# A change to a kernel

A Trainium2 kernel in Tile. Each change is traced through the code before it is run; then its result is given, and at the end why.

## The inputs

From the reference program:

~~~python
D_MODEL = 1024
BATCH = 1
SEQ = 512
DEPTH = 2
N_A = DEPTH // 2
N_B = DEPTH - N_A
MEM_LEN = 256
MEM_HEADS = 4
MEM_HEAD_DIM = D_MODEL // 8
MEM_WIDTH = MEM_HEADS * MEM_HEAD_DIM
CONV_DIM = D_MODEL
CONV_WIDTH = 3
FOX_HEADS = 8
FOX_HEAD_DIM = D_MODEL // FOX_HEADS
FOX_WIDTH = FOX_HEADS * FOX_HEAD_DIM
D_FF = ((8 * D_MODEL // 3 + 255) // 256) * 256
Q_BLOCK = 128
RMS_EPS = 1e-6
NEG_INF = float(np.finfo(np.float32).min)
kernel_name = 'yoco_shortconv_fox_macaron_memory'
_drawn_inputs = setup_inputs
def setup_inputs(seed: int = 0) -> dict:
    key = jax.random.key(seed)
    ks = jax.random.split(key, 20)
    f32 = jnp.float32
    def w(k, shape, fan_in):
        return jax.random.normal(k, shape, f32) * (fan_in ** -0.5)
    def gain(k, shape):
        return 1.0 + 0.02 * jax.random.normal(k, shape, f32)
    a_in_cols = 3 * CONV_DIM + MEM_WIDTH
    b_in_cols = FOX_WIDTH + MEM_WIDTH
    return {
        'x': jax.random.normal(ks[0], (BATCH, SEQ, D_MODEL), f32),
        'mem': jax.random.normal(ks[1], (BATCH, MEM_LEN, D_MODEL), f32),
        'ffn_norm': gain(ks[2], (DEPTH, 2, D_MODEL)),
        'ffn_w_gate_up': w(ks[3], (DEPTH, 2, D_MODEL, 2 * D_FF), D_MODEL),
        'ffn_w_down': w(ks[4], (DEPTH, 2, D_FF, D_MODEL), D_FF),
        'mix_norm': gain(ks[5], (DEPTH, D_MODEL)),
        'mem_norm': gain(ks[6], (D_MODEL,)),
        'mem_w_kv': w(ks[7], (DEPTH, D_MODEL, 2 * MEM_WIDTH), D_MODEL),
        'a_w_in': w(ks[8], (N_A, D_MODEL, a_in_cols), D_MODEL),
        'a_conv_w': w(ks[9], (N_A, CONV_WIDTH, CONV_DIM), CONV_WIDTH),
        'a_w_out': w(ks[10], (N_A, CONV_DIM + MEM_WIDTH, D_MODEL), CONV_DIM + MEM_WIDTH),
        'kv_norm': gain(ks[11], (D_MODEL,)),
        'w_kvf': w(ks[12], (D_MODEL, 2 * FOX_WIDTH + FOX_HEADS), D_MODEL),
        'b_f': jax.random.uniform(ks[13], (FOX_HEADS,), f32, minval=1.0, maxval=6.0),
        'b_w_q': w(ks[14], (N_B, D_MODEL, b_in_cols), D_MODEL),
        'b_w_out': w(ks[15], (N_B, FOX_WIDTH + MEM_WIDTH, D_MODEL), FOX_WIDTH + MEM_WIDTH),
        'final_norm': gain(ks[16], (D_MODEL,)),
    }
def setup_inputs(seed=0):
    import zlib
    import numpy as np
    out = dict(_drawn_inputs(seed))
    spreads = {}
    factors = {'ffn_norm': 3.481, 'mem_norm': 8.0, 'kv_norm': 8.0, 'final_norm': 2.856}
    for name, (base, spread) in spreads.items():
        noise = np.random.default_rng([zlib.crc32(name.encode()), seed]).standard_normal(out[name].shape)
        drawn = base * np.exp(spread * noise) if base else spread * noise
        out[name] = __import__('jax').numpy.asarray(drawn.astype(out[name].dtype))
    for name, factor in factors.items():
        out[name] = (out[name] * factor).astype(out[name].dtype)
    return out
~~~

## The kernel

This version passes the check below. Parts that the changes do not touch are left out, as marked.

~~~python
# ... lines 1 to 4 stand in the diff
from concourse import mybir
from concourse._compat import with_exitstack
F32 = mybir.dt.float32
F32R = mybir.dt.float32r
AF = mybir.ActivationFunctionType
ALU = mybir.AluOpType
AX = mybir.AxisListType
PSUM = bass.MemoryType.PSUM
P = 128
T = 512
D = 1024
KD = D // P
FF = 2816
NF = FF // P
# ... lines 19 to 25 stand in the diff
TB = T // P
EPS = 1e-6
SCALE = P**-0.5
NEG = -(2.0**126)
# ... lines 30 to 40 stand in the diff
            self.units.append(({"ap": ap[:, at : at + w], "step": step}, None))
# ... lines 42 to 52 stand in the diff
        if q is None:
            ap, step = item["ap"], item["step"]
            w = ap.shape[1]
            item["raw"] = self.tile("wr")
            for a in range(0, w, step):
# ... lines 58 to 89 stand in the diff
        item, q = self.units[i]
        self.load_to(i + 1)
# ... lines 92 to 101 stand in the diff
            yield (
                self.nc.scalar.activation(hi[:, c], raw[:, c], AF.Copy),
                self.nc.vector.tensor_tensor(
# ... lines 105 to 110 stand in the diff
        while self.split < min(len(self.units), i + 1 + ahead):
# ... lines 112 to 118 stand in the diff
    nc = tc.nc
    cpool = ctx.enter_context(tc.tile_pool(name="cpool", bufs=1))
    wpool = ctx.enter_context(tc.tile_pool(name="wpool", bufs=2))
    spool = ctx.enter_context(tc.tile_pool(name="spool", bufs=1))
    small = ctx.enter_context(tc.tile_pool(name="small", bufs=4))
    ppool = ctx.enter_context(tc.tile_pool(name="ppool", bufs=1, space=PSUM))
    W = Weights(nc, wpool)
    count = [0]
# ... lines 127 to 133 stand in the diff
        return slot(tag, F32R), slot(tag, F32R)
    def keep(tile_):
        d = tc.dram_tile([P, T], F32, name=name("kept"))
        r = tile_.dtype == F32R
        nc.sync.dma_start(out=d, in_=tile_.bitcast(F32) if r else tile_)
        def back(tag="s"):
            t = slot(tag, tile_.dtype)
# ... lines 141 to 149 stand in the diff
    onesr, idr, maskr = (cpool.tile([P, P], F32R, name=s) for s in ("onesr", "idr", "maskr"))
    selr = cpool.tile([64, NH], F32R, name="selr")
# ... lines 152 to 160 stand in the diff
    def split_scaled(src, g, hi, lo):
        return nc.scalar.activation(hi, src, AF.Copy, scale=g), nc.vector.scalar_tensor_tensor(
            out=lo, in0=src, scalar=g, in1=hi.bitcast(F32), op0=ALU.mult, op1=ALU.subtract
        )
    class Stats:
        def __init__(self, n=T):
            self.n, self.ss, self.row, self.col = n, None, None, None
        def add(self, x, engine=nc.vector):
            sq = slot("t")
            i = nc.scalar.activation(sq, x, AF.Square)
            if self.ss is None:
                self.ss = sq
            else:
                engine.tensor_tensor(out=self.ss, in0=self.ss, in1=sq, op=ALU.add)
            return i
        def step1(self, c=None):
            c = c or slice(0, self.n)
            n = c.stop - c.start
            hi, lo = slot("t", F32R), slot("t", F32R)
            split(self.ss[:, c], hi[:, :n], lo[:, :n])
            tot = bank("aux")
            nc.tensor.matmul(tot[:, :n], onesr, hi[:, :n], start=True, stop=False)
            nc.tensor.matmul(tot[:, :n], onesr, lo[:, :n], start=False, stop=True)
            self.root = slot("t")
            nc.scalar.activation(self.root[:, :n], tot[:, :n], AF.Sqrt, bias=epst, scale=1.0 / D)
            self.row = small.tile([P, T], F32, tag="r", name=name("r"), bufs=2)
            for at in range(0, n, P):
                o = slice(at, at + P)
                nc.vector.reciprocal(self.row[:, o], self.root[:, o])
        def columns(self):
            nb = self.n // P
            ps = bank("aux")
            for b in range(nb):
                c = slice(b * P, (b + 1) * P)
                nc.tensor.transpose(ps[:, c], self.row[:, c], ident)
            self.col = small.tile([P, TB], F32, tag="rc", name=name("rc"))
            nc.scalar.activation(
                self.col[:, :nb], ps[:, : nb * P].rearrange("p (b c) -> p b c", c=P)[:, :, 0], AF.Copy
            )
    class Normed:
        def __init__(self, col):
            self.col, self.hi, self.lo = col, [None] * KD, [None] * KD
        def add(self, k, x):
            self.hi[k], self.lo[k] = parts()
            g = vec[:, self.col + k : self.col + k + 1]
            split_scaled(x, g, self.hi[k], self.lo[k])
    class Quad:
# ... lines 208 to 229 stand in the diff
            split(src, *q)
            self.of[n] = tuple(x[:, :H] for x in q)
            self.of[m] = tuple(x[:, H:] for x in q)
    class Quads:
        def __init__(self, col):
            self.col, self.x, self.quads = col, {}, [None] * KP
        def add(self, k, x):
            g = vec[:, self.col + k : self.col + k + 1]
            self.x[k] = slot("t")
            nc.scalar.activation(self.x[k], x, AF.Copy, scale=g)
            k %= KP
            if k in self.x and k + KP in self.x:
                self.quads[k] = Quad(self.x.pop(k), self.x.pop(k + KP))
# ... lines 243 to 253 stand in the diff
            for p in range(a + 1, b):
                pair(p)
            if i + 1 < len(GROUPS):
                pair(b)
# ... lines 258 to 271 stand in the diff
    plan_ffn(0)
    chunks(A["ain"])
    chunks(A["wout"][0])
    plan_ffn(1)
    plan_ffn(2)
    chunks(A["wqm"])
    chunks(A["wq"][:2])
    chunks(A["wout"][1, :2])
    chunks(A["wq"][2:])
    W.add(A["wf"], (KD * NH,))
    chunks(A["wv"])
    chunks(A["wk"])
    chunks(A["wout"][1, 2:])
    plan_ffn(3, last=True)
    X = [slot() for _ in range(KD)]
    M = [slot() for _ in range(KD // 2)]
    first = W.load()
    nc.sync.dma_start(out=vec, in_=A["vec"])
    for i, t in enumerate(M):
        if i % 2 == 0:
            next(first)
        k = slice(2 * i, 2 * i + 2)
        nc.sync.dma_start(out=t.rearrange("p (a m) -> p a m", m=ML), in_=A["memT"][:, k, :])
    nc.vector.memset(epst, EPS)
    zero = slot(dt=F32R)
    nc.vector.memset(zero.bitcast(F32), 0.0)
    warm = bank()
    for _ in range(10):
        nc.tensor.matmul(warm, zero[:, :P], zero, start=True, stop=True)
    def block(w, i):
        return w[0][:, i * P : (i + 1) * P], w[1][:, i * P : (i + 1) * P]
    def project(nd, n=T, mid=None):
        w = W.next()
        ps = bank()
        for k in range(KD):
            if mid and k == 2:
                mid()
            mm3(ps[:, :n], *block(w, k), nd.hi[k], nd.lo[k], k == 0, k == KD - 1)
        return ps
    def project_tokens(nd, nb, mid={}):
        ps = [bank() for _ in range(nb)]
        for half in range(4):
            if half in mid:
                mid[half]()
            wh, wl = W.next()
            for b in range(nb):
                c = slice(b * P, (b + 1) * P)
                for i in range(2):
# ... lines 320 to 405 stand in the diff
                    q.add(k, new[k])
                nst.add(new[k])
                if last:
                    last.add(k, new[k])
        def down(i):
            a, b = GROUPS[i]
            end = i == len(GROUPS) - 1
            for p in range(a, b):
                if p not in quad:
                    combine(p)
# ... lines 416 to 441 stand in the diff
                nc.vector.scalar_tensor_tensor(
                    out=y[:, c], in0=ps, scalar=0.5, in1=y[:, c], op0=ALU.mult, op1=ALU.add
                )
            last.finish((KP - 1, KD - 1), new, product, add)
        def pairs(p):
            pair(p)
            if not any(p == b for _, b in GROUPS) and p != GROUPS[-1][1] - 1:
                combine(p)
        order_ffn(pairs, down)
        return new, nst, nxt
    class OutProj:
        def __init__(self, x, y, nk, cols=None):
            self.x, self.y, self.nk, self.cols = x, y, nk, cols
            self.st, self.nxt = Stats(), [c() for c in cols or []]
            self.w, self.ps, self.done = {}, {}, [0] * KD
        def run(self, d, upto, ahead=Weights.SPLIT):
            per = KD // self.nk
            if d // per not in self.w:
                self.w[d // per] = W.next(ahead)
            if d not in self.ps:
                self.ps[d] = bank()
            for k in range(self.done[d], upto):
                wh, wl = block(self.w[d // per], d % per * self.nk + k)
                mm3(self.ps[d], wh, wl, *self.y[k], k == 0, k == self.nk - 1)
            self.done[d] = upto
        def finish(self):
            for d in range(KD):
                self.run(d, self.nk)
                k = d if self.nk == MH else BY_PAIRS[d]
                x = self.x[k]
                nc.vector.tensor_tensor(out=x, in0=x, in1=self.ps[d], op=ALU.add)
                if self.cols is not None:
                    for q in self.nxt:
                        q.add(k, x)
                    self.st.add(x)
            return self.st, self.nxt
    def scaled(ps, scalar, r):
        t = slot("t")
        nc.vector.scalar_tensor_tensor(
            out=t, in0=ps, scalar=scalar, in1=r, op0=ALU.mult, op1=ALU.mult
        )
        q = parts()
        split(t, *q)
        return q
    def col4(s):
        return small.tile([P, TB], F32, tag=s, name=name(s), bufs=4)
    def pipeline(n, lead, project_, scores, turn, values, fill):
        fill = list(fill)
        def ahead(i):
            if i < n:
                project_(i)
            elif fill:
# ... lines 494 to 512 left out
    def mem_heads(q, mk, mv, y):
        es, pts = {}, {}
        def scores(h):
            nm, sums, e, pair = col4("nm"), col4("su"), [], None
            for b in range(TB):
# ... lines 518 to 523 left out
                if b % 2:
                    nc.vector.tensor_reduce(
                        out=nm[:, b - 1 : b + 1], in_=ps.rearrange("p (a m) -> p a m", m=ML),
                        axis=AX.X, op=ALU.max, negate=True,
# ... lines 528 to 556 left out
    for k in range(KD):
        if k % 4 == 0:
            in_order(next(w0))
        if k % 2 == 0:
            both = parts()
        c = slice(k % 2 * ML, (k % 2 + 1) * ML)
        mn.hi[k], mn.lo[k] = both[0][:, c], both[1][:, c]
# ... lines 564 to 567 left out
    for _ in range(W.SPLIT):
        for pair in W.begin():
# ... lines 570 to 572 left out
    st, quads = Stats(), Quads(V_FFN)
# ... lines 574 to 584 left out
    for l in range(2):
        wait = []
        for h in range(MH):
            if l == 0 and h == 2:
                mem_stats()
            wait.append((h, project(mn, ML)))
# ... lines 591 to 599 left out
            for i, ps in wait:
                t, both = slot("t"), slot(dt=F32R)
# ... lines 602 to 609 left out
        for b, ps in enumerate(vs):
# ... lines 611 to 616 left out
    X, st, (nd,) = ffn(0, X, quads.quads, st, [lambda: Normed(V_MIX)])
    def queries(q, nd, st):
        wait = []
        def project_(h):
            wait.append((h, project(nd, mid=st.step1 if h == 1 else None)))
            if h:
                for i, ps in wait:
                    q[i] = scaled(ps, SCALE, st.row)
                wait.clear()
# ... lines 626 to 633 left out
        nc.scalar.activation(acc, v, AF.Copy, scale=w[2])
# ... lines 635 to 643 left out
    q, ym, yt, early = {}, {}, [], []
    def conv_early():
        early.append(project(nd))
        if len(early) == 3:
            conv_channels(0, *early)
    pipeline(
        MH, 3, queries(q, nd, st), *mem_heads(q, *mem_back(0), ym), [conv_early] * 4
    )
    for ch in range(1, KD):
        pc = early[3] if ch == 1 else project(nd)
        conv_channels(ch, pc, project(nd), project(nd))
    OutProj(X, ym, MH).finish()
    st, (quads,) = OutProj(X, yt, KD, [lambda: Quads(V_FFN + 8)]).finish()
    X, st2, (quads,) = ffn(1, X, quads.quads, st, [lambda: Quads(V_FFN + 16)])
    X0 = [keep(x) for x in X]
    X, st, (nd,) = ffn(2, X, quads.quads, st2, [lambda: Normed(V_MIX + 8)])
    q, ym, Q, kvn = {}, {}, {}, Normed(V_KV)
    def fox_query():
        Q[len(Q)] = scaled(project(nd), SCALE, st.row)
    pipeline(MH, 3, queries(q, nd, st), *mem_heads(q, *mem_back(1), ym), [fox_query] * 4)
    for k in range(KD):
        kvn.add(k, X0[k]("t"))
    OutProj(X, ym, MH).finish()
    for _ in range(4):
        fox_query()
    st2.columns()
    rkv, rkvc = st2.row, st2.col
    wf = W.next()
    psf = bank("aux")
    for k in range(KD):
        m = slice(k * NH, (k + 1) * NH)
        mm3(psf[:NH, :], wf[0][:, m], wf[1][:, m], kvn.hi[k], kvn.lo[k], k == 0, k == KD - 1)
    z, e, w1, lw, dw, rw = (slot("t")[:NH, :] for _ in range(6))
    nc.vector.tensor_tensor(out=z, in0=psf[:NH, :], in1=rkv[:NH, :], op=ALU.mult)
    nc.vector.tensor_scalar(out=z, in0=z, scalar1=vec[:NH, V_BF : V_BF + 1], scalar2=None, op0=ALU.add)
    nc.vector.scalar_tensor_tensor(out=e, in0=z, scalar=-1.0, in1=z, op0=ALU.mult, op1=ALU.min)
    nc.scalar.activation(e, e, AF.Exp)
    nc.vector.tensor_scalar(out=w1, in0=e, scalar1=1.0, scalar2=None, op0=ALU.add)
    nc.scalar.activation(lw, w1, AF.Ln)
    nc.vector.reciprocal(rw, w1)
    nc.vector.scalar_tensor_tensor(out=dw, in0=w1, scalar=-1.0, in1=e, op0=ALU.add, op1=ALU.subtract)
    nc.vector.tensor_tensor(out=dw, in0=dw, in1=rw, op=ALU.mult)
    nc.vector.tensor_tensor(out=lw, in0=lw, in1=dw, op=ALU.subtract)
    nc.vector.scalar_tensor_tensor(out=z, in0=z, scalar=0.0, in1=lw, op0=ALU.min, op1=ALU.subtract)
    cT, cp = slot("t"), slot(dt=F32R)
    nc.vector.memset(cT[:32, :], 0.0)
    nc.vector.memset(e, 1.0)
    nc.vector.tensor_tensor_scan(out=cT[:NH, :], data0=e, data1=z, initial=0.0, op0=ALU.mult, op1=ALU.add)
    nc.scalar.activation(cp[:32, :], cT[:32, :], AF.Copy)
    nc.vector.tensor_tensor(
        out=cp[32:64, :], in0=cT[:32, :], in1=cp[:32, :].bitcast(F32), op=ALU.subtract
    )
# ... lines 696 to 704 stand in the diff
    for b in range(TB):
        nc.tensor.transpose(
            pq[:, b * NH : (b + 1) * NH], cT[:NH, b * P : (b + 1) * P], ident[:NH, :NH]
        )
    cq = small.tile([P, TB, NH], F32, tag="cq", name="cq", bufs=1)
    nc.scalar.activation(cq.rearrange("p b h -> p (b h)"), pq[:, : TB * NH], AF.Copy)
    nc.scalar.activation(idr, ident, AF.Copy)
    nc.scalar.activation(maskr, cst[:, C_MASK : C_MASK + P], AF.Copy)
    nc.scalar.activation(selr, cst[:64, C_SEL:], AF.Copy)
    project_values(1)
    yt, kk, vv, es, pts = {}, {}, {}, {}, {}
    S_AT = [(1, 0), (2, 0), (1, P), (0, 0)]
    P_AT = [(0, 0), (1, 0), (2, 0), (1, 3 * P)]
    WIDTH = [T, T, 2 * P]
    def keys(h):
        kk[h] = scaled(project(kvn), 1.0, rkv)
    def scores(h):
        pc = bank("aux")
# ... lines 723 to 725 left out
        ck = slot("t")
        nc.scalar.activation(ck, pc, AF.Copy)
        mx, nm, sums = col4("mx"), col4("nm"), col4("su")
        ps, t = [bank() for _ in range(3)], [slot("t") for _ in range(3)]
        es[h] = [None] * TB
        for blocks in ((3,), (0, 2), (1,)):
            at = []
            for b in blocks:
                i, o = S_AT[b]
                n, c = (b + 1) * P, slice(b * P, (b + 1) * P)
                s, es[h][b] = ps[i][:, o : o + n], t[i][:, o : o + n]
                mm3(s, Q[h][0][:, c], Q[h][1][:, c], kk[h][0][:, :n], kk[h][1][:, :n], True, False)
                nc.tensor.matmul(s[:, c], idr, maskr, start=False, stop=True)
                at.append((b, s, n))
            for b, s, n in at:
                nc.vector.tensor_tensor_reduce(
                    out=es[h][b], in0=s, in1=ck[:, :n], scale=1.0, scalar=-3.0e38, op0=ALU.subtract,
                    op1=ALU.max, accum_out=mx[:, b : b + 1],
                )
        nc.vector.tensor_tensor(out=mx, in0=mx, in1=cq[:, :, h], op=ALU.add)
        nc.vector.tensor_tensor(out=nm, in0=cq[:, :, h], in1=mx, op=ALU.subtract)
        for b, o in enumerate(es[h]):
            nc.scalar.activation(o, o, AF.Exp, bias=nm[:, b : b + 1], accum_out=sums[:, b : b + 1])
        normalise(es[h], sums)
    def turn(h):
        vv[h] = parts()
        for b in range(TB):
            c = slice(b * P, (b + 1) * P)
            v = V[h // 4 * TB + b][:, h % 4 * P : (h % 4 + 1) * P]
            nc.scalar.activation(vv[h][0][:, c], v, AF.Copy)
            nc.gpsimd.tensor_tensor(out=vv[h][1][:, c], in0=v, in1=vv[h][0][:, c].bitcast(F32), op=ALU.subtract)
        pt = [bank() for _ in range(3)]
        pts[h] = [parts() for _ in range(3)]
        for i in range(3):
            for b in range(TB):
                if P_AT[b][0] == i:
                    for q in range(b, TB):
                        at = P_AT[b][1] + (q - b) * P
# ... lines 764 to 768 left out
    def values(h):
        ps = bank()
        for b in range(TB):
            i, at = P_AT[b]
# ... lines 773 to 785 left out
    st, (quads,) = op.finish()
    class Last:
# ... lines 788 to 792 left out
        def small(self, s):
            return small.tile([P, 2], F32, tag=s, name=name(s), bufs=2)
        def gain(self, d, y, h):
            n = self.N
            nc.scalar.activation(
                self.xg[h][d // 2][:, d % 2 * n : (d % 2 + 1) * n], y[:, h * n : (h + 1) * n], AF.Copy,
                scale=vec[:, V_FIN + d : V_FIN + d + 1],
            )
        def add(self, d, y):
            for h in range(2):
                self.gain(d, y, h)
        def columns(self, tot, x, at, first=False, last=False):
# ... lines 805 to 809 left out
        def finish(self, ks, x, product, add):
            n = self.N
            cs = [slice(0, n), slice(n, T)]
            tot, sq, diag, row = [None] * 2, [None] * 2, [None] * 2, [None] * 2
# ... lines 814 to 821 left out
            def sums(h):
                for i in range(2):
                    self.columns(tot[h], sq[h], i * n, last=i == 1)
                root, r = self.small("root"), self.small("rinv")
                nc.scalar.activation(root, tot[h][:, :2], AF.Sqrt, bias=epst, scale=1.0 / D)
                nc.vector.reciprocal(r, root)
                diag[h] = slot("t")
                nc.vector.tensor_tensor(
                    out=diag[h][:, :n].rearrange("p (b c) -> p b c", c=P),
                    in0=ident.unsqueeze(1).to_broadcast([P, 2, P]),
                    in1=r.unsqueeze(2).to_broadcast([P, 2, P]),
                    op=ALU.mult,
                )
                for k in ks:
                    self.gain(k, x[k], h)
            def rows(h):
                rb = bank()
                nc.tensor.matmul(rb[:, :n], ones, diag[h][:, :n], start=True, stop=True)
                row[h] = slot("t")
                nc.scalar.activation(row[h][:, :n], rb[:, :n], AF.Copy)
            def results(h, engines):
                for i, engine in enumerate(engines):
                    o = slot("t").rearrange("p (a t) -> p a t", t=n)
                    engine.tensor_tensor(
                        out=o, in0=self.xg[h][i].rearrange("p (a t) -> p a t", t=n),
                        in1=row[h][:, :n].unsqueeze(1).to_broadcast([P, 2, n]), op=ALU.mult,
# ... lines 848 to 850 left out
            for h in range(2):
                for i in range(2):
                    ps = bank()
                    mid = {2: lambda h=h: before(h)} if i == 0 else {}
                    if h == 1 and i == 1:
                        mid = {0: lambda: sums(0)}
                    product(i, ps[:, :n], h, mid)
# ... lines 858 to 860 left out
            sums(1)
            rows(1)
            results(1, [v, v, v, g])
    ffn(3, X, quads.quads, st, [], last=Last())
def laid_out(a):
    f = np.float32
    def tiles(w):
        k, n = w.shape[-2] // P, w.shape[-1] // P
        v = w.reshape(*w.shape[:-2], k, P, n, P)
        return np.moveaxis(v, (-2, -3), (-4, -3))
    def pairs(t, per):
        n = t.shape[0]
        v = t.reshape(n // per, per, *t.shape[1:])
        return np.ascontiguousarray(np.moveaxis(v, 1, 2)).reshape(n // per, P, -1)
    def moving(w):
        n = w.shape[1] // T
        v = w.reshape(2, 4, P, n, T).transpose(3, 0, 2, 1, 4)
        return np.ascontiguousarray(v).reshape(2 * n, P, 4 * T)
    def cols(v):
        return np.asarray(v).reshape(-1, P).T
    g = {}
    g["xT"] = np.ascontiguousarray(a["x"][0].T.reshape(KD, P, T).transpose(1, 0, 2))
    g["memT"] = np.ascontiguousarray(a["mem"][0].T.reshape(KD, P, ML).transpose(1, 0, 2))
    gu = tiles(a["ffn_w_gate_up"].reshape(4, D, 2 * FF))
    gate, up = gu[:, :NF], gu[:, NF:]
# ... lines 886 to 897 stand in the diff
    g["mkv"] = np.stack(
        [np.concatenate([pairs(tiles(mkv[l][:, :T]), 2), moving(mkv[l][:, T:])]) for l in range(2)]
    )
    t = tiles(a["a_w_in"][0])
    order = [24, 25, 26, 27] + [i for c in range(KD) for i in (8 + c, 16 + c, c)]
    g["ain"] = pairs(t[order], 2)
    def outw(w):
        t = tiles(w)
        return np.concatenate([pairs(t[:, :, KD:], 4), pairs(t[BY_PAIRS][:, :, :KD], 2)])
    g["wout"] = np.stack([outw(a["a_w_out"][0]), outw(a["b_w_out"][0])])
    kvf = a["w_kvf"]
    g["wv"] = moving(kvf[:, D : 2 * D])
    g["wf"] = np.ascontiguousarray(kvf[:, 2 * D :].reshape(KD, P, NH).transpose(1, 0, 2)).reshape(P, -1)
    tk, tq = tiles(kvf[:, :D]), tiles(a["b_w_q"][0])
    g["wqm"] = pairs(tq[NH:], 2)
    g["wk"], g["wq"] = pairs(tk, 2), pairs(tq[:NH], 2)
    vec = np.zeros((P, NVEC), f)
    vec[:, V_FFN : V_FFN + 32] = cols(a["ffn_norm"])
# ... lines 916 to 919 left out
    vec[:, V_CONV : V_CONV + 24] = a["a_conv_w"][0].reshape(3, KD, P).transpose(2, 1, 0).reshape(P, 24)
    vec[:NH, V_BF] = a["b_f"]
    g["vec"] = vec
    cst = np.zeros((P, NCONST), f)
    cst[:, C_ID : C_ID + P] = np.eye(P)
    cst[:, C_ONE : C_ONE + P] = 1.0
    cst[:, C_MASK : C_MASK + P] = np.where(np.triu(np.ones((P, P)), 1) > 0, NEG, 0.0)
    cst[np.arange(NH), C_SEL + np.arange(NH)] = 1.0
    cst[32 + np.arange(NH), C_SEL + np.arange(NH)] = 1.0
    g["cst"] = cst
    return g
def kernel(**inputs):
    import concourse.bacc as bacc
    from concourse.bass_utils import run_bass_kernel_spmd
    given = laid_out({k: np.asarray(v) for k, v in inputs.items()})
    nc = bacc.Bacc("TRN2", target_bir_lowering=False, num_devices=1, dynamic_dma_scratch_size=2048)
    arrays, aps = {}, {}
    for k, v in given.items():
        v = np.ascontiguousarray(v)
        arrays[f"in_{k}"] = v
        aps[k] = nc.dram_tensor(
            f"in_{k}", v.shape, mybir.dt.from_np(v.dtype), kind="ExternalInput"
        ).ap()
    out = nc.dram_tensor("out_0", (P, KD, T), F32, kind="ExternalOutput").ap()
# ... lines 944 to 947 left out
    return np.ascontiguousarray(got.transpose(1, 0, 2).reshape(D, T).T)[None]
~~~

## The check

Each version is built for the chip and then run in the instruction-level simulator with its race detector on. The run must end, and the outputs must be finite and agree with the reference within bounds. A version can fail by a data race, a semaphore race, a deadlock, NaN or inf, wrong values, a read of memory that it has not written, or a refusal by the build. The simulator fills memory that was never written with NaN and refuses most reads of bytes that still belong to an earlier tile. Tile gives a tile its slot at its first write; tiles of one tag take their slots in the order in which the code first writes them, while other ready work may be reordered; a deadlock over slots is found when the kernel is built. The race detector takes semaphore waits and drains, with what follows from them, as order. Queue order serves between TensorE's matmuls and transposes, except in the row-tile case below; on another engine it does not order a compute instruction's write after an earlier compute instruction's read, whatever the distance. It also counts as data races, when nothing orders them, two engines on one PSUM bank and 32-partition quadrant, reads included; two matmuls from different row tiles of one tiling mode into one bank and quadrant; and two Pool instructions in which different Q7 cores both read or both write the same 16 partitions, the cores being counted from each operand's start partition. A wait on an engine's compute instruction covers its earlier compute instructions. Most reads of SBUF or PSUM bytes last written under another tensor's name are refused, padding included.

## Change 1, to the kernel above

~~~diff
--- before.py
+++ after.py
@@ -1,4 +1,4 @@
-from contextlib import ExitStack
+from contextlib import ExitStack, nullcontext
 import numpy as np
 import concourse.bass as bass
 import concourse.tile as tile
@@ -19,7 +19,7 @@
 H = T // 2
 KP = KD // 2
 BY_PAIRS = [k for d in range(KP) for k in (d, d + KP)]
-GROUPS = [(0, 3), (3, 6), (6, 9), (9, 11)]
+GROUPS = [(0, 4), (4, 8), (8, 11)]
 ML = 256
 MH = 4
 NH = 8
@@ -30,11 +30,12 @@
 V_FFN, V_MIX, V_MEM, V_KV, V_FIN, V_CONV, V_BF, NVEC = 0, 32, 48, 56, 64, 72, 96, 97
 C_ID, C_ONE, C_MASK, C_SEL, NCONST = 0, 128, 256, 384, 392
 class Weights:
-    LOAD, SUMS, SPLIT = 8, 5, 2
+    LOAD, SPLIT = 8, 2
+    CHAIN = [(0, 0), (1, 1), (3, 0), (2, 2), (2, 0), (3, 2), (1, 0)]
     def __init__(self, nc, pool):
         self.nc, self.pool = nc, pool
         self.units, self.parts = [], {}
-        self.loaded = self.summed = self.split = self.used = 0
+        self.loaded = self.split = self.used = self.count = 0
     def add(self, ap, widths=(1024, 1024), step=1024):
         at = 0
         for w in widths:
@@ -42,11 +43,13 @@
             at += w
         assert at == ap.shape[1]
     def block(self, ap):
-        item = {"ap": ap, "w": ap.shape[1] // 4}
-        return [(item, q) for q in range(4)]
-    def tile(self, tag, dt=F32, bufs=4):
-        n = self.count = getattr(self, "count", 0) + 1
-        return self.pool.tile([P, 1024], dt, tag=tag, name=f"{tag}{n}", bufs=bufs)
+        w = ap.shape[1] // 4
+        item = {"ap": [ap[:, i * w : (i + 1) * w] for i in range(4)], "w": w, "raw": {}}
+        self.units += [(item, q) for q in range(7)]
+    def tile(self, tag, dt=F32):
+        self.count += 1
+        bufs = {"wr": 3, "ws": 2, "wh": 4, "wl": 4}[tag]
+        return self.pool.tile([P, 1024], dt, tag=tag, name=f"{tag}{self.count}", bufs=bufs)
     def load(self):
         item, q = self.units[self.loaded]
         self.loaded += 1
@@ -58,32 +61,14 @@
                 c = slice(a, min(a + step, w))
                 self.nc.sync.dma_start(out=item["raw"][:, c], in_=ap[:, c])
                 yield
-        elif "r" not in item:
-            w = item["w"]
-            item["r"] = [self.tile("wr") for _ in range(2)]
-            for r, a in zip(item["r"], (0, 2 * w)):
-                self.nc.sync.dma_start(out=r[:, : 2 * w], in_=item["ap"][:, a : a + 2 * w])
+        elif self.CHAIN[q][1] not in item["raw"]:
+            a, to = self.CHAIN[q]
+            t = item["raw"][to] = self.tile("wr" if to else "ws")
+            self.nc.sync.dma_start(out=t[:, : item["w"]], in_=item["ap"][a])
     def load_to(self, n):
         while self.loaded < min(len(self.units), n):
             for _ in self.load():
                 pass
-    def sums(self):
-        item, q = self.units[self.summed]
-        self.summed += 1
-        if q is None or "s" in item:
-            return
-        self.load_to(self.summed)
-        w, (r0, r1) = item["w"], item["r"]
-        a11, a12, a22, a21 = r0[:, :w], r0[:, w : 2 * w], r1[:, :w], r1[:, w : 2 * w]
-        item["s"] = sa, sb = [self.tile("ws") for _ in range(2)]
-        tt = self.nc.gpsimd.tensor_tensor
-        tt(out=sa[:, :w], in0=a21, in1=a22, op=ALU.add)
-        tt(out=sa[:, w : 2 * w], in0=sa[:, :w], in1=a11, op=ALU.subtract)
-        tt(out=sb[:, :w], in0=a12, in1=sa[:, w : 2 * w], op=ALU.subtract)
-        tt(out=sb[:, w : 2 * w], in0=a11, in1=a21, op=ALU.subtract)
-    def sums_to(self, n):
-        while self.summed < min(len(self.units), n):
-            self.sums()
     def begin(self):
         i = self.split
         self.split += 1
@@ -92,10 +77,9 @@
         if q is None:
             step, raw, w = item["step"], item["raw"], item["ap"].shape[1]
         else:
-            self.sums_to(i + 1)
-            w = item["w"] * (1 if q == 3 else 2)
-            step, raw = w, (item["r"][0], *item["s"], item["r"][1])[q]
-        hi, lo = self.tile("wh", F32R, 4), self.tile("wl", F32R, 4)
+            step = w = item["w"]
+            raw = item["raw"][self.CHAIN[q][1]]
+        hi, lo = self.tile("wh", F32R), self.tile("wl", F32R)
         self.parts[i] = (hi, lo)
         for a in range(0, w, step):
             c = slice(a, min(a + step, w))
@@ -105,6 +89,11 @@
                     out=lo[:, c], in0=raw[:, c], in1=hi[:, c].bitcast(F32), op=ALU.subtract
                 ),
             )
+        if q is not None:
+            for a, to in self.CHAIN[q + 1 :]:
+                if to == self.CHAIN[q][1]:
+                    self.nc.gpsimd.dma_start(out=raw[:, :w], in_=item["ap"][a], accum_op=ALU.add)
+                    break
     def next(self, ahead=SPLIT):
         i = self.used
         self.used += 1
@@ -112,7 +101,6 @@
             for _ in self.begin():
                 pass
         self.load_to(i + 1 + self.LOAD)
-        self.sums_to(i + 1 + self.SUMS)
         return self.parts.pop(i)
 @with_exitstack
 def model(ctx: ExitStack, tc: tile.TileContext, A, out):
@@ -127,7 +115,7 @@
     def name(s):
         count[0] += 1
         return f"{s}_{count[0]}"
-    SLOTS = {"s": 58, "t": 16}
+    SLOTS = {"s": 63, "t": 16}
     def slot(tag="s", dt=F32):
         return spool.tile([P, T], dt, tag=tag, name=name(tag), bufs=SLOTS[tag])
     def parts(tag="s"):
@@ -141,9 +129,17 @@
             nc.sync.dma_start(out=t.bitcast(F32) if r else t, in_=d)
             return t
         return back
-    def bank(tag="mm", n=T):
-        bufs = {"mm": 7, "aux": 1}[tag]
-        return ppool.tile([P, n], F32, tag=tag, name=name(tag), bufs=bufs)
+    spare = []
+    def banks():
+        return ppool.tile([P, 2 * T], F32, tag="mm", name=name("mm"), bufs=3)
+    def bank(tag="mm"):
+        if tag == "aux":
+            return ppool.tile([P, T], F32, tag="aux", name=name("aux"), bufs=2)
+        if not spare:
+            two = banks()
+            spare.append(two[:, T:])
+            return two[:, :T]
+        return spare.pop()
     cst = cpool.tile([P, NCONST], F32, name="cst")
     vec = cpool.tile([P, NVEC], F32, name="vec")
     epst = cpool.tile([P, 1], F32, name="epst")
@@ -152,9 +148,10 @@
     ident = cst[:, C_ID : C_ID + P]
     ones = cst[:, C_ONE : C_ONE + P]
     def mm3(ps, wh, wl, xh, xl, first, last, more=False):
-        nc.tensor.matmul(ps, wh, xh, start=first, stop=False, skip_group_check=more)
+        i = nc.tensor.matmul(ps, wh, xh, start=first, stop=False, skip_group_check=more)
         nc.tensor.matmul(ps, wh, xl, start=False, stop=False, skip_group_check=more)
         nc.tensor.matmul(ps, wl, xh, start=False, stop=last, skip_group_check=more)
+        return i
     def split(src, hi, lo):
         nc.scalar.activation(hi, src, AF.Copy)
         nc.vector.tensor_tensor(out=lo, in0=src, in1=hi.bitcast(F32), op=ALU.subtract)
@@ -208,22 +205,23 @@
         def __init__(self, b1, b2, whole=False):
             ts = slot("t"), slot("t")
             b11, b12, b21, b22 = b1[:, :H], b1[:, H:], b2[:, :H], b2[:, H:]
-            t1, t2, t3, t4 = ts[0][:, :H], ts[0][:, H:], ts[1][:, :H], ts[1][:, H:]
+            t1, t3, t2, t4 = ts[0][:, :H], ts[0][:, H:], ts[1][:, :H], ts[1][:, H:]
             tt = nc.gpsimd.tensor_tensor
-            tt(out=t1, in0=b12, in1=b11, op=ALU.subtract)
-            tt(out=t2, in0=b22, in1=t1, op=ALU.subtract)
-            tt(out=t4, in0=b21, in1=t2, op=ALU.subtract)
             tt(out=t3, in0=b22, in1=b12, op=ALU.subtract)
+            tt(out=t1, in0=b11, in1=b12, op=ALU.subtract)
+            tt(out=t2, in0=t1, in1=b22, op=ALU.add)
+            tt(out=t4, in0=t2, in1=b21, op=ALU.subtract)
             self.of = {}
             self.two(b11, "B11")
             self.four(b2, "B21", "B22")
-            self.four(ts[0], "T1", "T2")
-            self.four(ts[1], "T3", "T4")
+            self.four(ts[0], "T1", "T3")
+            self.two(t2, "T2", True)
+            self.two(t4, "T4")
             if whole:
                 self.two(b12, "B12")
-        def two(self, src, n):
+        def two(self, src, n, turned=False):
             q = slot(dt=F32R)
-            split(src, q[:, :H], q[:, H:])
+            (split_scaled if turned else split)(src, *([-1.0] if turned else []), q[:, :H], q[:, H:])
             self.of[n] = (q[:, :H], q[:, H:])
         def four(self, src, n, m):
             q = parts()
@@ -243,11 +241,6 @@
     def chunks(ap):
         for i in range(ap.shape[0]):
             W.add(ap[i])
-    def by_two(items):
-        for a in range(0, len(items), 2):
-            pair = [W.block(ap) for ap in items[a : a + 2]]
-            for q in range(4):
-                W.units += [u[q] for u in pair]
     def order_ffn(pair, down):
         pair(0)
         for i, (a, b) in enumerate(GROUPS):
@@ -258,14 +251,13 @@
             down(i)
     def plan_ffn(n, last=False):
         def down(i):
-            items = [A[f"dn{i}"][n, d] for d in range(KP)]
+            W.block(A[f"dn{i}"][n, 0])
             if last and i == len(GROUPS) - 1:
-                by_two(items[:2])
-                W.units += W.block(items[2])
-                W.add(A["dnl"], (1024,))
+                W.block(A["dns"])
+                W.add(A["dnl"], (A["dnl"].shape[1] // 2,) * 2)
             else:
-                by_two(items)
-        order_ffn(lambda p: by_two([A["gu"][n, 2 * p], A["gu"][n, 2 * p + 1]]), down)
+                W.block(A[f"dn{i}"][n, 1])
+        order_ffn(lambda p: W.block(A["gu"][n, p]), down)
     W.add(A["mkv"][0, 0], step=512)
     chunks(A["mkv"][0, 1:])
     chunks(A["mkv"][1])
@@ -320,86 +312,118 @@
                     k, m = 2 * half + i, slice(i * T, (i + 1) * T)
                     mm3(ps[b], nd.hi[k][:, c], nd.lo[k][:, c], wh[:, m], wl[:, m], k == 0, k == KD - 1)
         return ps
-    UNITS = [("B11", "B21"), ("T1", "T2"), ("B22", "T3"), ("T4",)]
+    UNITS = ["B11", "B21", "T3", "T4", "T2", "T1", "B22"]
+    primed = []
     def products(items, quads, early=()):
         nk = len(quads)
-        banks = [{} for _ in items]
         late = [k for k in range(nk) if k not in early]
-        held = []
-        def product(b, ps, w, half, n, ks):
+        qs = []
+        for it in items:
+            q = banks()
+            new = len(primed) < 3
+            if new:
+                primed.append(q)
+            qs.append((q, not new))
+            it.seeded = not new
+        begun, held = {}, []
+        def product(i, u, n, w, ks):
+            q, seeded = qs[i]
+            at = {"B21": 0, "T3": T + H, "T4": T + H}.get(n, T)
+            ps = q[:, at : at + H]
             for k in ks:
-                c = slice((half * nk + k) * P, (half * nk + k + 1) * P)
-                begins = n in ("B11", "B21", "T1")
-                first = begins and k == (early or late)[0]
-                mm3(ps[:, :H], w[0][:, c], w[1][:, c], *quads[k].of[n], first, k == late[-1], not begins)
-        at = {"B11": ("x", "x1"), "B21": ("y", "y"), "T1": ("z", "z1"), "T2": ("x", "x2"),
-              "B22": ("z", "z2"), "T3": ("x", "x3"), "T4": ("x", "x4")}
-        for u, names in enumerate(UNITS):
-            for it, b in zip(items, banks):
-                w = W.next()
-                for half, n in enumerate(names):
-                    bank_, said = at[n]
-                    if n in ("B11", "B21", "T1"):
-                        b[bank_] = bank()
-                    if u == 0 and early:
-                        product(b, b[bank_], w, half, n, early)
-                        held.append((it, b, b[bank_], w, half, n, said))
-                    else:
-                        product(b, b[bank_], w, half, n, range(nk))
-                        it(said, b[bank_][:, :H])
-            if u == 0 and early:
-                for it, b, ps, w, half, n, said in held:
-                    product(b, ps, w, half, n, late)
-                    it(said, ps[:, :H])
+                c = slice((i * nk + k) * P, (i * nk + k + 1) * P)
+                first = k == (early or late)[0] and (n == "B11" or n == "B21" and not seeded)
+                with tc.issue_after(begun[i]) if n == "T3" and k == 0 else nullcontext():
+                    m = mm3(ps, w[0][:, c], w[1][:, c], *quads[k].of[n], first, k == late[-1], not first)
+                if n == "B11" and first:
+                    begun[i] = m.ins
+            return ps
+        for u, n in enumerate(UNITS):
+            w = W.next()
+            for i, it in enumerate(items):
+                if u < 2 and early:
+                    ps = product(i, u, n, w, early)
+                    held.append((i, it, u, n, w))
+                else:
+                    ps = product(i, u, n, w, range(nk))
+                    it(n, ps, qs[i][0])
+            if u == 1:
+                for i, it, u_, n_, w_ in held:
+                    it(n_, product(i, u_, n_, w_, late), qs[i][0])
     def ffn(n, x, quads, st, cols, last=None):
         nst, nxt = Stats(), [c() for c in cols]
         new = list(x)
         hidden, quad = {}, {}
-        def gated(j):
-            g, h = slot("t"), slot("t")
-            def read(said, ps):
-                if said in ("x1", "x2"):
-                    nc.scalar.activation(g[:, :H] if said == "x1" else g[:, H:], ps, AF.Copy)
-                elif said in ("y", "z2"):
-                    o = g[:, :H] if said == "y" else g[:, H:]
-                    nc.vector.tensor_tensor(out=o, in0=ps, in1=o, op=ALU.add)
-                    if said == "z2":
-                        nc.vector.tensor_tensor(out=g, in0=g, in1=st.row, op=ALU.mult)
-                        nc.scalar.activation(g, g, AF.Silu)
-                        nc.gpsimd.tensor_tensor(out=g, in0=g, in1=st.row, op=ALU.mult)
-                elif said == "z1":
-                    nc.scalar.activation(h[:, H:], ps, AF.Copy)
-                elif said == "x3":
-                    nc.vector.tensor_tensor(out=h[:, H:], in0=ps, in1=h[:, H:], op=ALU.add)
-                    nc.vector.tensor_tensor(out=h[:, H:], in0=h[:, H:], in1=g[:, H:], op=ALU.mult)
-                else:
-                    nc.vector.tensor_tensor(out=h[:, :H], in0=ps, in1=g[:, :H], op=ALU.mult)
-                    hidden[j] = h
-            return read
+        primed.clear()
+        spare.clear()
+        class Gated:
+            def __init__(self, j):
+                self.j, self.a, self.b = j, slot("t"), slot("t")
+            def __call__(self, n, ps, q):
+                both = q.rearrange("p (a t) -> p a t", t=T)
+                y, c, z = q[:, :H], q[:, H:T], q[:, T + H :]
+                a, b = self.a, self.b
+                if n == "B11":
+                    if p_first(self.j):
+                        st.step1()
+                        turned()
+                    to = y if self.seeded else b[:, :H]
+                    nc.scalar.activation(to, ps, AF.Copy)
+                elif n == "B21" and not self.seeded:
+                    nc.vector.tensor_tensor(out=y, in0=y, in1=b[:, :H], op=ALU.add)
+                elif n == "T3":
+                    nc.scalar.activation(a[:, :H], ps, AF.Copy)
+                elif n == "T2":
+                    nc.scalar.activation(a[:, H:], ps, AF.Copy)
+                    nc.vector.tensor_tensor(out=z, in0=z, in1=a[:, H:], op=ALU.add)
+                elif n == "T1":
+                    nc.vector.tensor_tensor(out=c, in0=ps, in1=a[:, :H], op=ALU.add)
+                    nc.vector.tensor_tensor(
+                        out=b.rearrange("p (a t) -> p a t", t=H), in0=both[:, :, H:],
+                        in1=less[0].rearrange("p (a t) -> p a t", t=H), op=ALU.mult,
+                    )
+                elif n == "B22":
+                    g = slot("t")
+                    nc.vector.tensor_tensor(
+                        out=g.rearrange("p (a t) -> p a t", t=H), in0=both[:, :, :H],
+                        in1=st.row.rearrange("p (a t) -> p a t", t=H), op=ALU.mult,
+                    )
+                    nc.scalar.activation(g, g, AF.Silu)
+                    for o, i in ((slice(0, H), slice(H, T)), (slice(H, T), slice(0, H))):
+                        nc.gpsimd.tensor_tensor(out=g[:, o], in0=g[:, o], in1=b[:, i], op=ALU.mult)
+                    hidden[self.j] = g
+        less = []
+        def p_first(j):
+            return j == 0
+        def turned():
+            r = small.tile([P, T], F32, tag="nr", name=name("nr"), bufs=1)
+            for o, i in ((slice(0, H), slice(H, T)), (slice(H, T), slice(0, H))):
+                nc.scalar.activation(r[:, o], st.row[:, i], AF.Copy, scale=-1.0)
+            less.append(r)
         def pair(p):
-            its = [gated(2 * p), gated(2 * p + 1)]
-            if p == 0:
-                first = its[0]
-                def its0(said, ps):
-                    if said == "x1":
-                        st.step1()
-                    first(said, ps)
-                its[0] = its0
-            products(its, quads, (0, 1) if p == 0 else ())
+            products([Gated(2 * p), Gated(2 * p + 1)], quads, (0, 1) if p == 0 else ())
         def combine(p):
             whole = last and p >= GROUPS[-1][0]
             quad[p] = Quad(hidden.pop(2 * p), hidden.pop(2 * p + 1), whole)
-        def added(d):
-            where = {"x1": (d, 0), "y": (d, 0), "z1": (d + KP, 1), "x2": (d, 1), "z2": (d, 1),
-                     "x3": (d + KP, 1), "x4": (d + KP, 0)}
-            def read(said, ps):
-                k, h = where[said]
-                c = slice(h * H, (h + 1) * H)
-                x = new[k][:, c]
-                nc.vector.scalar_tensor_tensor(
-                    out=x, in0=ps, scalar=0.5, in1=x, op0=ALU.mult, op1=ALU.add
-                )
-            return read
+        class Added:
+            def __init__(self, d):
+                self.d = d
+                self.sb = None
+            def __call__(self, n, ps, q):
+                y = q[:, :H]
+                if n == "B11":
+                    nc.scalar.activation(y, ps, AF.Copy)
+                elif n in ("T3", "T4", "T2", "T1"):
+                    o = new[self.d + KP][:, H:] if n in ("T3", "T1") else new[self.d + KP][:, :H]
+                    nc.vector.scalar_tensor_tensor(
+                        out=o, in0=ps, scalar=-0.5, in1=o, op0=ALU.mult, op1=ALU.add
+                    )
+                elif n == "B22":
+                    o = new[self.d].rearrange("p (a t) -> p a t", t=H)
+                    nc.vector.scalar_tensor_tensor(
+                        out=o, in0=q.rearrange("p (a t) -> p a t", t=T)[:, :, :H], scalar=0.5, in1=o,
+                        op0=ALU.mult, op1=ALU.add,
+                    )
         def out(d):
             for k in (d, d + KP):
                 for q in nxt:
@@ -416,26 +440,28 @@
             qs = [quad.pop(p) for p in range(a, b)]
             if end and last:
                 last.begin(nst)
-            early = range(len(qs) - 1) if end else ()
             for d in (0, 2):
                 if end and last and d == 2:
-                    products([added(2)], qs)
+                    products([Added(2)], qs)
                     out(2)
                     last_tiles(qs)
                     return
-                products([added(d), added(d + 1)], qs, early if d == 0 else ())
+                products([Added(d), Added(d + 1)], qs)
                 if end:
                     out(d)
                     out(d + 1)
             if not end:
                 combine(b)
         def last_tiles(qs):
-            w, n = W.next(), 2 * len(qs)
+            n, ws = 2 * len(qs), []
             def product(i, ps, h, mid={}):
+                if len(ws) == i:
+                    ws.append(W.next())
+                w = ws[i]
                 for f in range(n):
                     if f in mid:
                         mid[f]()
-                    o = (i * n + f) * P
+                    o = f * P
                     x = qs[f // 2].of[("B11", "B12", "B21", "B22")[f % 2 * 2 + h]]
                     mm3(ps, w[0][:, o : o + P], w[1][:, o : o + P], *x, f == 0, f == n - 1)
             def add(y, ps, c):
@@ -696,9 +722,7 @@
     V = []
     def project_values(n):
         for b, ps in enumerate(project_tokens(kvn, TB)):
-            if b % 2 == 0:
-                v = W.tile("ws")
-            V.append(v[:, b % 2 * T : (b % 2 + 1) * T])
+            V.append(slot())
             nc.scalar.activation(V[-1], ps, AF.Copy, scale=rkvc[:, b : b + 1])
     project_values(0)
     pq = bank("aux")
@@ -886,12 +910,20 @@
     def blocks(a11, a12, a22, a21):
         v = np.concatenate([a11, a12, a22, a21], axis=-2)
         return np.ascontiguousarray(v).reshape(*v.shape[:-2], -1)
-    g["gu"] = blocks(gate[..., :KP, :], gate[..., KP:, :], up[..., KP:, :], up[..., :KP, :])
+    def two(v, axis):
+        v = v.reshape(*v.shape[:axis], v.shape[axis] // 2, 2, *v.shape[axis + 1 :])
+        v = np.moveaxis(v, axis + 1, axis + 2)
+        return v.reshape(*v.shape[: axis + 2], -1, P)
+    g["gu"] = blocks(
+        *(two(v, 1) for v in (gate[..., :KP, :], gate[..., KP:, :], up[..., KP:, :], up[..., :KP, :]))
+    )
     dn = tiles(a["ffn_w_down"].reshape(4, FF, D))
     for i, (p, q) in enumerate(GROUPS):
         f1, f2 = slice(2 * p, 2 * q, 2), slice(2 * p + 1, 2 * q, 2)
         m1, m2 = dn[:, :KP], dn[:, KP:]
-        g[f"dn{i}"] = blocks(m1[..., f1, :], m1[..., f2, :], m2[..., f2, :], m2[..., f1, :])
+        four = m1[..., f1, :], m1[..., f2, :], m2[..., f2, :], m2[..., f1, :]
+        g[f"dn{i}"] = blocks(*(two(v, 1) for v in four))
+    g["dns"] = blocks(*(v[3, 2] for v in four))
     rest = slice(2 * GROUPS[-1][0], NF)
     g["dnl"] = np.concatenate([dn[3, k][:, rest].reshape(P, -1) for k in (KP - 1, KD - 1)], axis=1)
     mkv = a["mem_w_kv"]
~~~

### Trace

1. The diff, in order.
- Imports: `nullcontext`.
- `GROUPS`: four groups (3, 3, 3, 2 pairs) become three (4, 4, 3).
- `Weights`: `CHAIN`, with seven units per block. Raw tiles are `wr` (3 bufs) and `ws` (2), against 4 and 4. The Pool sums give way to accumulating DMAs.
- `SLOTS["s"]`: 58 to 63.
- `bank`/`banks`: tag `mm` is 3 tiles of [P, 1024], `aux` is 2 tiles of [P, 512].
- `mm3` returns its first matmul.
- `Quad`: new T1..T4, with T2 and T4 stored through `two`.
- `plan_ffn`, `products`, `Gated`, `Added`: new order, seeded PSUM, new tile `nr`.
- `last_tiles`: two units of `dnl`.
- `project_values`: V moves from `ws` to `s` slots.
- `laid_out`: `two`, `dn{i}`, `dns`.

2. Layouts. `tiles` gives [.., n, P, k, P]. `two(gate[..., :4, :], 1)` goes (4,22,P,4,P) to (4,11,P,8,P), and `blocks` gives (4,11,P,4096), so `w` = 1024, one tile width. `c = (i * nk + k) * P` with nk = 4 ends at 1024. Group (8,11): nk = 3, `dn2` has width 3072 and w = 768. `dns` takes `v[3, 2]`, which is (P,3,P), giving 1536 and w = 384. `dnl` is 2*6*128 = 1536, added as two of 768; `last_tiles` reads `f * P` up to 6*128 = 768. All indices stay inside.

3. Weight chain. raw0 takes a11, then +a21, +a22, +a12. raw1 is a12. raw2 is a22, then +a21. Units in order are a11, a12, a11+a21, a22, a11+a21+a22, a22+a21, and the full sum. `UNITS` pairs them with B11, B21, T3, T4, T2, T1, B22. Do positive sums fit the Winograd form? With the second row of A taken as negated they do: `turned` scales by -1 and `Added` uses `scalar=-0.5` for row `d + KP`. The algebra is coherent. Each accumulate is issued from `nc.gpsimd`, as the Trainium skill's page on DMA bandwidth and descriptors requires, and writes `raw` after the generator's reads of it have been traced.

4. SBUF bytes per partition. Weights go from 16*4096 to 13*4096, which is -12288. `s` gains 5*2048 = +10240. `nr` is [P, 512] fp32 = +2048. The sum is 0, so space is unchanged.

5. PSUM. `mm` is 3*2 banks and `aux` is 2, so 8 banks, which fits. Product outputs are 256 columns at 0, T or T+H, each inside one bank. B11 at T starts with `first` and clears the second bank's bits. T3 at T+H has no start, and `issue_after(begun[i])` puts it behind B11. T4 then adds onto T3 at the same place. `begun[i]` is set at B11, two units before T3. This closes.

6. Slots of tag `s`. How many are alive at the first `down`? Count one `Quad`:
- `two(b11, "B11")`: `q = slot(dt=F32R)`, 1.
- `four(b2, "B21", "B22")`: `q = parts()`, 2.
- `four(ts[0], "T1", "T3")`: 2.
- `two(t2, "T2", True)`: 1.
- `two(t4, "T4")`: 1.
That is 7 slots. The old version also had 1 + 2 + 2 + 2 = 7.

7. Order of the first ffn. `order_ffn` runs pair 0, then pairs 1, 2, 3 (`range(a + 1, b)` with b = 4), then `pair(b)` = 4, then `down(0)`. In `pairs`, `combine(p)` runs unless p is some group's b (4, 8, 11) or 10. So 0, 1, 2 and 3 are all combined before `down(0)`, and 4 only after it. In the old code, groups of three gave quads 0, 1, 2 before `down(0)`.

8. Live `s` tiles when `combine(3)` ends:
- `X = [slot() for _ in range(KD)]`: 8, updated in place through `new`, alive throughout.
- input `quads`: KP = 4 quads * 7 = 28, needed by pairs 5 to 10, which come after `down(0)`.
- quads 0..3 of the hidden: 4 * 7 = 28.
Total 64, against 63. The old total was 8 + 28 + 21 = 57 against 58, consistent with a passing kernel. Quads 0..2 bring the new total to 57, six further tiles of quad 3 (B11, two for B2, two for T1/T3, T2) bring it to 63, and quad 3's T4 finds no slot.

9. Can a slot be freed before that T4 is needed?
- X tiles: they are targets of `down(0)` and of later groups, then read by `out`. Not free.
- Quads 0..3: `down(0)` calls `products` for d = 0 and again for d = 2 with the same `qs`, so each name is read again by d = 2. None frees before d = 2's units.
- Input quads: every name is read by each remaining pair up to 10.

10. Could the scheduler pull d = 2 ahead of d = 0's T4? The T4 unit of d = 0 accumulates over all four `quads[k]`, including quad 3's missing tile. T2 writes at T in the same bank as T4's output at T+H, and `Added` makes VectorE read T4's `ps` before it. Bank-level tracking keeps that read before T2's matmuls, and T1 and B22 follow in the same bank. So d = 0 cannot finish, and both its `banks()` tiles stay held. d = 2 asks for two more of three, and its second item must wait. Item 2 alone could at most occupy the third tile, while every quad tile also needs item 3's reads before release. No quad tile frees.

11. Could later pairs run first and release the input quads? Pairs 5 on ask for two `banks()` tiles each, first written after those of d = 2, whose second item has no tile. They cannot start, and `combine(4)`'s `s` tiles stand behind the missing T4 in tag order too. The wait closes on itself: quad 3's T4 needs a slot, the slot needs d = 2 or pairs 5..10, those need PSUM held by d = 0, and d = 0 needs quad 3's T4.

12. Could one of the counted tiles not be an `s` tile? `Quads.add` and Quad's `ts` take `slot("t")`, and the hidden `g` is `slot("t")`; none of these were counted. `two` calls `slot(dt=F32R)` with default tag `s`, and `four` calls `parts()` with default `s`. Memory K/V come back through `mem_back`, whose lines are left out; if any stayed resident they could only add. The count is a lower bound.

13. Remaining places. The seeded B21 relies on bits left set at columns 0..H of a `mm` slot while ACT writes the data; `primed` handles three tiles, but whether they are three different slots is not shown. V's eight extra `s` slots land in the forgetting-attention phase, where left-out lines prevent a full sum. Neither comes before the slot cycle, which is met at build time in the first ffn.

14. Weighing. Shapes, algebra, SBUF bytes and PSUM bank totals close. The slot count does not: 64 tiles of tag `s` must be alive together and 63 exist, on every schedule. The forecast is a deadlock over slots, found when the kernel is built.

Verdict before the run: it deadlocks (chance of passing: 6 in 100).

### Result

The version deadlocked.

~~~text
DeadlockException: Deadlock detected!
Tile s_206_1851 (needed by I-1852, InstActivation from kernel.py::156) is waiting for a slot of tag 's' of pool 'spool' (bufs=63); all of that tag's slots are held by s_104_686, s_105_689, s_106_690, s_107_693, s_108_694, s_109_697, s_110_700, s_117_752, s_118_755, s_119_756, s_120_759, s_121_760, s_122_763, s_123_766, s_149_1065, s_150_1068, s_151_1069, s_152_1072, s_153_1073, s_154_1076, s_155_1079, s_166_1323, s_167_1326, s_168_1327, s_169_1330, s_170_1331, s_171_1334, s_172_1337, s_183_1580, s_184_1583, s_185_1584, s_186_1587, s_187_1588, s_188_1591, s_189_1594, s_1_77, s_200_1837, s_201_1 [cut]
Tile wh154_2245 (needed by I-2247, InstActivation from kernel.py::87) is waiting for a slot of tag 'wh' of pool 'wpool' (bufs=4); all of that tag's slots are held by wh145_2123, wh147_2152, wh150_2185, wh152_2215.
Tile wr166_2377 (needed by I-2378, InstDMACopy from kernel.py::67) is waiting for a slot of tag 'wr' of pool 'wpool' (bufs=3); all of that tag's slots are held by wr144_2095, wr149_2157, wr161_2315.
Tile ws175_2500 (needed by I-2501, InstDMACopy from kernel.py::67) is waiting for a slot of tag 'ws' of pool 'wpool' (bufs=2); all of that tag's slots are held by ws141_2052, ws158_2280.
If the tiles on a line above must be live at the same time, raise bufs= for their tag or give some of them another tag.
  line 976, in kernel: with tile.TileContext(nc) as tc:
~~~

## Why change 1 failed

Another version passed the same check. Against the failing version:

~~~diff
--- before.py
+++ after.py
@@ -115,7 +115,7 @@
     def name(s):
         count[0] += 1
         return f"{s}_{count[0]}"
-    SLOTS = {"s": 63, "t": 16}
+    SLOTS = {"s": 65, "t": 14}
     def slot(tag="s", dt=F32):
         return spool.tile([P, T], dt, tag=tag, name=name(tag), bufs=SLOTS[tag])
     def parts(tag="s"):
@@ -148,9 +148,9 @@
     ident = cst[:, C_ID : C_ID + P]
     ones = cst[:, C_ONE : C_ONE + P]
     def mm3(ps, wh, wl, xh, xl, first, last, more=False):
-        i = nc.tensor.matmul(ps, wh, xh, start=first, stop=False, skip_group_check=more)
-        nc.tensor.matmul(ps, wh, xl, start=False, stop=False, skip_group_check=more)
-        nc.tensor.matmul(ps, wl, xh, start=False, stop=last, skip_group_check=more)
+        i = nc.tensor.matmul(ps, wh, xh, start=first, stop=more, skip_group_check=more)
+        nc.tensor.matmul(ps, wh, xl, start=False, stop=more, skip_group_check=more)
+        nc.tensor.matmul(ps, wl, xh, start=False, stop=last or more, skip_group_check=more)
         return i
     def split(src, hi, lo):
         nc.scalar.activation(hi, src, AF.Copy)
@@ -334,7 +334,7 @@
                 c = slice((i * nk + k) * P, (i * nk + k + 1) * P)
                 first = k == (early or late)[0] and (n == "B11" or n == "B21" and not seeded)
                 with tc.issue_after(begun[i]) if n == "T3" and k == 0 else nullcontext():
-                    m = mm3(ps, w[0][:, c], w[1][:, c], *quads[k].of[n], first, k == late[-1], not first)
+                    m = mm3(ps, w[0][:, c], w[1][:, c], *quads[k].of[n], first, True, True)
                 if n == "B11" and first:
                     begun[i] = m.ins
             return ps
~~~

The rule comes from the check text and the message: a tile takes a slot of its tag at its first write, and waits while live tiles hold them all. The new `GROUPS = [(0, 4), (4, 8), (8, 11)]` makes `order_ffn` run `combine` for pairs 0 to 3 before `down(0)`. Each `Quad` takes 1 + 2 + 2 + 1 + 1 = 7 `s` tiles. Live together are 8 for `X`, 4 * 7 = 28 for the input quads that later pairs still read, and 4 * 7 = 28 hidden ones: 64 against `SLOTS = {"s": 63, "t": 16}`. The old grouping needed 8 + 28 + 21 = 57 of 58.

The holder list, though cut, fits: runs of seven end with s_183 to s_189, then s_200 and s_201 appear. The waiting s_206 is the seventh tile from s_200, so it is likely the last quad's `self.two(t4, "T4")`, reached through `split`. `down(0)` needs it, and only `down(0)` and later pairs would free slots. Weights are drawn in order, so `wh`, `wr` and `ws` stall behind it.

The line `SLOTS = {"s": 65, "t": 14}` gives the 64 tiles room within the same bytes and cures the fault. The other hunks alter matmul `stop` flags and, for the starting matmuls in `products`, `skip_group_check`; neither holds a slot.

On a chip. The build stops while the instructions are being ordered, so no program exists and nothing reaches a chip.

The trace in hindsight. Steps 6 to 8 decided it: seven tiles per quad, then 8 + 28 + 28 = 64 against 63, with the last quad's T4 named as the tile left out; s_206 after s_200 agrees. The byte sum in step 4 recounts to 0, and the old 57 of 58 holds. Steps 10 and 11 close the cycle through held PSUM tiles, while the message names `s`, `wh`, `wr` and `ws` and no PSUM tag in what is printed. The weight rings, which `W.next()` draws in order, are the link those steps left unsaid. Step 13 rested on left-out lines for V and left open whether the three primed tiles are distinct; the build stop settles neither, and the passing version keeps both constructions. Step 12 covered the unseen `mem_back` by a lower bound.

To carry over. When a change enlarges the groups that are combined before their consumer runs, recount the tiles of the tag live at that point, persistent and input ones included, against its `bufs`. An unchanged byte total says nothing about this count.
